# A change to a kernel

A Trainium2 kernel in Tile. Each change is traced through the code before it is run; then its result is given, and at the end why.

## The inputs

From the reference program:

~~~python
D_MODEL = 1024
BATCH = 1
SEQ = 512
DEPTH = 2
CHUNK = 64
Q_BLOCK = 128
N_MIXERS = 2
MEM_LEN = 256
MEM_WIDTH = D_MODEL // 4
MEM_HEADS = 4
MEM_HEAD_DIM = MEM_WIDTH // MEM_HEADS
TOKEN_WIDTH = D_MODEL - MEM_WIDTH
MIX_WIDTH = TOKEN_WIDTH + MEM_WIDTH
DIFF_HEAD_DIM = 64
DIFF_HEADS = TOKEN_WIDTH // (2 * DIFF_HEAD_DIM)
DIFF_PROJ = 3 * TOKEN_WIDTH + MEM_WIDTH
GLA_HEADS = 4
GLA_V_DIM = TOKEN_WIDTH // GLA_HEADS
GLA_K_DIM = GLA_V_DIM // 2
GLA_GATE_RANK = 16
GLA_GATE_TAU = 16.0
GLA_PROJ = 2 * GLA_HEADS * GLA_K_DIM + 2 * TOKEN_WIDTH + GLA_GATE_RANK + MEM_WIDTH
REL_BUCKETS = 32
REL_MAX_DIST = 128
D_FF = ((8 * D_MODEL // 3 + 127) // 128) * 128
CONV_WIDTH = 3
EPS = 1e-6
N_DIFF_LAYERS = (DEPTH + N_MIXERS - 1) // N_MIXERS
N_GLA_LAYERS = DEPTH // N_MIXERS
kernel_name = 'hybrid_diffattn_gla_memxattn_convffn'
_drawn_inputs = setup_inputs
def setup_inputs(seed: int = 0) -> dict:
    key = jax.random.key(seed)
    ks = jax.random.split(key, 21)
    f32 = jnp.float32
    def nrm(k, shape, scale):
        return jax.random.normal(k, shape, f32) * scale
    def gain(k, shape):
        return 1.0 + 0.05 * jax.random.normal(k, shape, f32)
    return {
        'x': nrm(ks[0], (BATCH, SEQ, D_MODEL), 1.0),
        'mem': nrm(ks[1], (BATCH, MEM_LEN, D_MODEL), 1.0),
        'rel_bias': nrm(ks[2], (REL_BUCKETS, DIFF_HEADS), 0.5),
        'attn_norm': gain(ks[3], (DEPTH, D_MODEL)),
        'ffn_norm': gain(ks[4], (DEPTH, D_MODEL)),
        'mem_norm': gain(ks[5], (DEPTH, D_MODEL)),
        'w_in_diff': nrm(ks[6], (N_DIFF_LAYERS, D_MODEL, DIFF_PROJ), D_MODEL ** -0.5),
        'diff_qk_norm': gain(ks[7], (N_DIFF_LAYERS, 2, DIFF_HEAD_DIM)),
        'diff_lambda': nrm(ks[8], (N_DIFF_LAYERS, 4, DIFF_HEAD_DIM), 0.1),
        'diff_out_norm': gain(ks[9], (N_DIFF_LAYERS, 2 * DIFF_HEAD_DIM)),
        'w_in_gla': nrm(ks[10], (N_GLA_LAYERS, D_MODEL, GLA_PROJ), D_MODEL ** -0.5),
        'gla_gate_w': nrm(ks[11], (N_GLA_LAYERS, GLA_GATE_RANK, GLA_HEADS * GLA_K_DIM), GLA_GATE_RANK ** -0.5),
        'gla_gate_b': nrm(ks[12], (N_GLA_LAYERS, GLA_HEADS * GLA_K_DIM), 0.1),
        'gla_out_norm': gain(ks[13], (N_GLA_LAYERS, GLA_V_DIM)),
        'w_mem_kv': nrm(ks[14], (DEPTH, D_MODEL, 2 * MEM_WIDTH), D_MODEL ** -0.5),
        'mem_qk_norm': gain(ks[15], (DEPTH, 2, MEM_HEAD_DIM)),
        'w_out': nrm(ks[16], (DEPTH, MIX_WIDTH, D_MODEL), MIX_WIDTH ** -0.5),
        'w_up': nrm(ks[17], (DEPTH, D_MODEL, 2 * D_FF), D_MODEL ** -0.5),
        'conv_w': nrm(ks[18], (DEPTH, CONV_WIDTH, 2 * D_FF), CONV_WIDTH ** -0.5),
        'conv_b': nrm(ks[19], (DEPTH, 2 * D_FF), 0.02),
        'w_down': nrm(ks[20], (DEPTH, D_FF, D_MODEL), D_FF ** -0.5),
    }
def setup_inputs(seed=0):
    import zlib
    import numpy as np
    out = dict(_drawn_inputs(seed))
    spreads = {}
    factors = {'mem_norm': 8.0,
     'gla_gate_b': 3.493,
     'gla_out_norm': 12.316,
     'mem_qk_norm': 8.0,
     'conv_b': 2.956}
    for name, (base, spread) in spreads.items():
        noise = np.random.default_rng([zlib.crc32(name.encode()), seed]).standard_normal(out[name].shape)
        drawn = base * np.exp(spread * noise) if base else spread * noise
        out[name] = __import__('jax').numpy.asarray(drawn.astype(out[name].dtype))
    for name, factor in factors.items():
        out[name] = (out[name] * factor).astype(out[name].dtype)
    return out
~~~

## The kernel

This version passes the check below. Parts that the changes do not touch are left out, as marked.

~~~python
import math
from bisect import bisect
from collections import deque
from contextlib import ExitStack
from itertools import cycle
import concourse.bass as bass
import concourse.tile as tile
from concourse import mybir
from concourse._compat import with_exitstack
F32 = mybir.dt.float32
F32R = mybir.dt.float32r
I32 = mybir.dt.int32
AF = mybir.ActivationFunctionType
ALU = mybir.AluOpType
AX = mybir.AxisListType
PSUM = bass.MemoryType.PSUM
DRAM = bass.MemoryType.DRAM
D = 1024
S = 512
KT = D // 128
NB = S // 128
MEM = 256
DFF = 2816
NJ = 2 * DFF // 128
EPS = 1e-6
LAM_INIT = 0.8 - 0.6 * math.exp(-0.3 * 0)
WTILE = 1024
HALVES = (6, 5)
XS = 36
WB = 6
TOGETHER = (((0, 2), (0, 0)), ((0, 3),), ((0, 1), (1, 1)), ((1, 2), (1, 0)), ((1, 3),))
NT = 3 * len(TOGETHER)
VNAMES = ('v0', 'v0', 'v2')
SCRIPT = """
    17.75 P0 3.9
    L0 a3 P1 8.45 a0 0.97
    L1 1.94 a1 T0
    L2 3.57 a2
    L3 T1 4.86 N2 V0 T2 N3 V1 12.33
    L4 P2 6.17 V2 T3
    L5 s0 T4 2.27 V3
    L6 P3 b1 V4 5.2 T5
    L7 T6 F0 7.14 b0
    L8 V5 T7 8.42 V6 s1 N5 N4 F1
    L9 V7 P4 b2 4.45 T8 T9 s2 3.0
    L10 V8 3.55 X P5 q0
    L11 b3 V9 T10 4.2
    L12 F2 V10 s3 T11 3.8 q1 k0
    L13 3.15 l0 V11 T12 3.65
    L14 F3 t0 3.3 V12 T13 t1 l1 3.9 T14 l2 t2 2.3 O k1 t3 s4 l3 v0 t4 V13 V14 t6 t5 1.3 t7 F4 v1 s5 F5 6.15 ! 4.55
"""
ORDER = (('v', 0), ('qk', 1), ('kv', 0), ('qk', 2), ('vm', 2), ('kv', 1))
GLA = ("""
    3.25 g q0 2.0
    z0
    z1
    z2 3.9
    z3 1.95 q1 6.7 E
""", """
    l0 6.85 t0 t3
    l1
    d0 t2 1.55 t1 11.5 t5 14.85 t7 t4 7.15 p0 9.85 k0 t6
    s0
    d1 S0 a0 v0 v1 a1 S1 p1 o0 o1
    s1 r0 k1 a2
    d2 a3 p2 8.85 S2 0.75 o2 S3 G0 k2 o3 r1
    s2 a4 6.5 a5 S4 2.6 G1 S5
    d3 p3 o4 1.95 f0 0.65 o5 14.95 f1 r2
    s3 f2 a6 G2 1.95 k3 X 3.25 a7 0.65 S6 o6 1.0 f3 S7 o7 r3 13.25 G3 f4 f5
""")
K8 = tuple(range(KT))
C4 = tuple(range(4))
PASS = ([[(0, (0, 1, 2)), (1, (0, 1, 2)), (2, (0, 1, 2)), (3, (0, 1, 2))],
         [(0, (3, 4, 6, 7, 5)), (1, (3, 4, 6, 7, 5)), (2, (3, 4, 6, 7, 5)), (3, (3, 4, 6, 7, 5))]],
        [[(0, (0, 1, 2, 6, 7)), (1, (0, 1, 2, 6, 7)), (2, (0, 1, 2, 6, 7)), (3, (0, 1, 2))],
         [(0, (3, 4, 5)), (1, (3, 4, 5)), (2, (3, 4, 5)), (3, (6, 7, 3, 4, 5))]])
def _pieces():
    plan = []
    def piece(key, name, i, ks, *ranges):
        plan.append((key, name, i, ks, ranges))
    for l in range(2):
        if l == 0:
            w = "w_in_diff"
            piece(("qk", 0), w, 0, K8, (0, 256), (768, 1024))
            for key in ORDER:
                if key[0] == "qk":
                    p = key[1]
                    piece(key, w, 0, K8, (256 * p, 256 * p + 256), (768 + 256 * p, 1024 + 256 * p))
                elif key[0] == "kv":
                    piece(key, "w_mem_kv", key[1], K8, (0, 512))
                elif key[0] == "vm":
                    p = key[1]
                    piece(key, w, 0, K8, (1536 + 256 * p, 1792 + 256 * p), (2304, 2560))
                else:
                    p = key[1]
                    piece(key, w, 0, K8, (1536 + 256 * p, 2048 + 256 * p))
        else:
            w = "w_in_gla"
            piece(("gm", 1), w, 0, K8, (2304, 2576))
            for c in range(5):
                piece(("g", c), w, 0, K8, (512 * c, min(512 * c + 512, 2304)))
        for i, part in enumerate(PASS[l]):
            for c, ks in part:
                piece(("o", l, i, c), "w_out", l, ks, (256 * c, 256 * c + 256))
        base = 0
        for nq in HALVES:
            for q in range(base, base + nq):
                piece(("ua", l, q), "w_up", l, K8, (256 * q, 256 * q + 256))
                piece(("ug", l, q), "w_up", l, K8, (DFF + 256 * q, DFF + 256 * q + 256))
            for c in range(4):
                piece(("dn", l, base, c), "w_down", l, tuple(range(2 * base, 2 * base + 2 * nq)),
                      (256 * c, 256 * c + 256))
            base += nq
    return plan
def _blocks():
    out = []
    for key, name, i, ks, ranges in _pieces():
        w = sum(b - a for a, b in ranges)
        step = WTILE // w
        out.append([(name, i, ks[j:j + step], ranges, w) for j in range(0, len(ks), step)])
    return out
class Filler:
    def __init__(self):
        self.q = deque()
        self.credit = 0.0
    def add(self, cost, fn):
        self.q.append((cost, fn))
    def mark(self, name):
        self.q.append((0.0, name))
    def _pop(self):
        cost, fn = self.q.popleft()
        if isinstance(fn, str):
            return fn
        fn()
        self.credit -= cost
        return None
    def fill(self, us):
        self.credit = min(self.credit, 0.0) + us
        while self.q and (self.credit > 0 or isinstance(self.q[0][1], str)):
            self._pop()
    def need(self, name):
        if any(fn == name for _, fn in self.q):
            credit = self.credit
            while self._pop() != name:
                pass
            self.credit = credit
    def flush(self):
        while self.q:
            self._pop()
        self.credit = 0.0
@with_exitstack
def trunk(ctx, tc, head_d, x_t, mem_t, wpack, cols_a_d, cols_d, conv_d, gate_d, rel_bias, diff_lambda, consts, onehot, out):
    nc = tc.nc
    mm = nc.tensor.matmul
    V, A, G = nc.vector, nc.scalar, nc.gpsimd
    perm = ctx.enter_context(tc.tile_pool(name="perm", bufs=1))
    xs = ctx.enter_context(tc.tile_pool(name="xs", bufs=1))
    wp = ctx.enter_context(tc.tile_pool(name="wp", bufs=2))
    cp = ctx.enter_context(tc.tile_pool(name="cp", bufs=4))
    ps = ctx.enter_context(tc.tile_pool(name="ps", bufs=2, space=PSUM))
    dr = ctx.enter_context(tc.tile_pool(name="dr", bufs=1, space=DRAM))
    ctx.enter_context(tc.manual_schedule(engines={mybir.EngineType.PE}))
    def bank(tag):
        return ps.tile([128, 512], F32, name=f"ps_{tag}", tag=tag)
    def xtile():
        return xs.tile([128, S], F32, name="xt", tag="xs", bufs=XS)
    def split_tiles(pool=None, tag="xs", bufs=XS):
        pool = pool or xs
        return (pool.tile([128, S], F32R, name=tag + "h", tag=tag, bufs=bufs),
                pool.tile([128, S], F32R, name=tag + "l", tag=tag, bufs=bufs))
    def small(name, bufs=None):
        return cp.tile([128, 16], F32, name=name, tag=name, bufs=bufs)
    def blk(b, w=128):
        return slice(w * b, w * b + w)
    C = perm.tile([128, 536], F32, name="C")[:, :512]
    ident = C[:, 0:128]
    MP, MF = C[:, 128:256].bitcast(I32), C[:, 256:384].bitcast(I32)
    ones = C[:, 384:512]
    eps = perm.tile([128, 1], F32, name="eps")
    V.memset(eps, EPS)
    def transpose(dst, src):
        n = src.shape[0]
        nc.tensor.transpose(dst, src, ident[:n, :n])
    def tables(name):
        tc.keep_in_program_order(A.preload_act_table_set(name))
    def newton(v, y, t):
        V.tensor_mul(t, y, y)
        V.scalar_tensor_tensor(t, t, -0.5, v, op0=ALU.mult, op1=ALU.mult)
        V.scalar_tensor_tensor(y, t, 1.5, y, op0=ALU.add, op1=ALU.mult)
    def rsqrt(src, n, inv, on_dve=False, y=None, later=False):
        v, t = small("rs_v")[:, :n], small("rs_t")[:, :n]
        y = small("rs_y")[:, :n] if y is None else y
        V.tensor_scalar(v, src, inv, EPS, op0=ALU.mult, op1=ALU.add)
        if on_dve:
# ... lines 195 to 197 left out
            newton(v, y, t)
        else:
            A.activation(y, src, AF.Ln, scale=inv, bias=eps)
            A.activation(y, y, AF.Exp, scale=-0.5)
# ... lines 202 to 204 left out
        return y
    plan, blocks, made = _pieces(), _blocks(), []
    at = [0]
    def split_weights(c, raw, hi, lo, pin=False):
        ins = A.copy(hi[:, c], raw[:, c])
        if pin:
            tc.keep_in_program_order(ins)
        V.tensor_sub(lo[:, c], raw[:, c], hi[:, c].bitcast(F32))
    def raw_tile():
        return wp.tile([128, WTILE], F32, name="raw", tag="raw", bufs=3)
    def load_raw(raw, n):
        nc.sync.dma_start(raw[:, :n], wpack[at[0], :, :n])
        at[0] += 1
        return raw
    order = [(i, len(b[2]), b[4]) for i, piece in enumerate(blocks) for b in piece]
    first_of = [sum(len(q) for q in blocks[:i]) for i in range(len(blocks) + 1)]
    done, raw_q = [0], deque()
    def ahead():
        while len(raw_q) < 3 and done[0] + len(raw_q) < len(order):
            _, n, w = order[done[0] + len(raw_q)]
            raw_q.append(load_raw(raw_tile(), n * w))
    def make_block(raws=None):
        i, n, w = order[done[0]]
        if raws is None:
            ahead()
            raw = raw_q.popleft()
        else:
            raw = raws.pop(0)
        done[0] += 1
        while len(made) <= i:
            made.append([])
        hi, lo = (wp.tile([128, WTILE], F32R, name=t, tag=t, bufs=WB) for t in ("whi", "wlo"))
# ... lines 237 to 241 left out
    def weights(key, by_block=False):
        i = used[0]
        assert plan[i][0] == key, (plan[i][0], key)
        limit = first_of[i] + WB if by_block else first_of[min(i + 2, len(plan))]
        while done[0] < min(max(limit, first_of[i + 1]), len(order)):
            make_block()
        used[0] += 1
        parts, made[i] = made[i], None
        return parts
    def freed(i, k):
        if k in [sum(len(b[2]) for b in blocks[i][:j + 1]) - 1 for j in range(len(blocks[i]))] and done[0] < len(order):
            make_block()
    def split(hi, lo, src, gain):
        A.activation(hi, src, AF.Copy, scale=gain)
        V.scalar_tensor_tensor(lo, src, gain, hi.bitcast(F32), op0=ALU.mult, op1=ALU.subtract)
    F = Filler()
    def gemm(sh, sl, nb, key, w, evac, hook=None, late=False):
        got, open_ = [], {}
        piece = [q[0] for q in plan].index(key)
        def unit(b, k0, k1):
            if not got:
                got.extend(weights(key, True))
            if k0 == 0:
                open_[b] = bank("lg" if late and b > 1 else "mm")[:, :w]
            p = open_[b]
            for k in range(k0, k1):
                hi, lo = got[k]
                mm(p, sh[k][:, blk(b)], hi, start=k == 0, stop=False)
                mm(p, sh[k][:, blk(b)], lo, start=False, stop=False)
                mm(p, sl[k][:, blk(b)], hi, start=False, stop=k == KT - 1)
                if b == nb - 1:
                    freed(piece, k)
            if k1 == KT:
                if hook is not None and b == 0:
                    hook()
                evac(b, open_.pop(b))
        units = [(b, k) for b in range(nb) for k in range(0, KT, 2)]
        if late:
            units.sort(key=lambda u: u[0] == nb - 1 or u[1] == KT - 2)
        for b, k in units:
            F.add(6 * w / 2370.0, lambda b=b, k=k: unit(b, k, k + 2))
    def product(p, parts, n, pairs, ids=None):
        ids = range(len(parts)) if ids is None else ids
        first, last = (ids[0], ids[-1]) if len(ids) == len(parts) else (0, len(parts) - 1)
        for i in ids:
            (hi, lo), (bh, bl) = parts[i], pairs[i]
            mm(p, hi[:, blk(n)], bh, start=i == first, stop=False)
            mm(p, hi[:, blk(n)], bl, start=False, stop=False)
            mm(p, lo[:, blk(n)], bh, start=False, stop=i == last)
    xT = [None] * KT
    xh, xl = [None] * KT, [None] * KT
    xres = dr.tile([KT, 128, S], F32, name="xres")
    bias_d = dr.tile([6, 640], F32, name="bias_d")
    cols_a = perm.tile([128, 32], F32, name="cols_a")
    cols = perm.tile([128, 26], F32, name="cols")
    cv = [perm.tile([128, 4, NJ], F32, name=f"cv{l}") for l in range(2)]
    nlam = perm.tile([128, 1], F32, name="nlam")
    kmT = [None, perm.tile([128, 2, MEM], F32, name="kmT1")]
    vm = [None, perm.tile([128, 2, MEM], F32, name="vm1")]
    r_x = perm.tile([128, 3, 4], F32, name="r_x")
    r_mem = perm.tile([128, 2], F32, name="r_mem")
    def col(i, t=cols):
        return t[:, i:i + 1]
# ... lines 305 to 312 left out
    def group_norm(pool, y, nb, ng, d, on_dve=False):
        ss = small("ss")
        for b in range(0, nb, 2):
            sq = xtile()[:, :2 * ng * d]
            A.activation(sq, y[:, b:b + 2].rearrange("p b n -> p (b n)"), AF.Square)
            V.reduce_sum(ss[:, b * ng:(b + 2) * ng], sq.rearrange("p (g d) -> p g d", d=d), axis=AX.X)
        r = rsqrt(ss[:, :nb * ng], nb * ng, 1.0 / d, on_dve)
        yv = y.rearrange("p b (g d) -> p (b g) d", d=d)
        V.tensor_mul(yv, yv, r.unsqueeze(2).to_broadcast([128, nb * ng, d]))
    def bias_rows(rb, oh, bs):
        for c in (slice(0, 512), slice(512, 640)):
            n = c.stop - c.start
            p = bank("lg")
            mm(p[:6, :n], rb, oh[:, c], start=True, stop=True)
            V.tensor_copy(bs[c.start // 512], p[:6, :n])
    def lam(lv, lp):
        l2 = small("l2", 1)[:, :2]
        lv4 = lv.rearrange("p (a c b) -> p a c b", a=2, c=2)
        V.tensor_mul(lp, lv4[:, :, 0], lv4[:, :, 1])
        V.reduce_sum(l2, lp, axis=AX.X)
        A.activation(l2, l2, AF.Exp)
        V.scalar_tensor_tensor(nlam, l2[:, 1:2], -LAM_INIT, l2[:, 0:1], op0=ALU.add, op1=ALU.subtract)
    tables("natural_log_exp_and_others")
    memT = [xtile() for _ in range(4)]
    first = [bank("mm"), bank("mm"), bank("sm"), bank("sm")]
    def squares(src, acc):
        sq = xtile()
        A.activation(sq, src, AF.Square)
        if acc[0] is not None:
            V.tensor_add(sq, sq, acc[0])
        acc[0] = sq
    def token_rsqrt(tag, sq, nb, y, on_dve=False):
        p = bank(tag)
        for b in range(nb):
            mm(p[:, b:b + 1], sq[:, blk(b)], ones[:, 0:1], start=True, stop=True)
        return rsqrt(p[:, :nb], nb, 1.0 / D, on_dve, y=y)
    def small_vectors():
        for c in (c_dq, c_mq(0), c_mq(1)):
            V.tensor_scalar_mul(c, c, 0.125)
        V.tensor_scalar_mul(c_do, c_do, 1.0 - LAM_INIT)
        for t in range(3):
            V.tensor_scalar_mul(c_go(t), c_go(t), 0.5)
        lam(lv, xtile()[:, 0:128].rearrange("p (a b) -> p a b", a=2))
    E = mybir.EngineType
    load = nc.sync.dma_start
    with tc.tile_pool(name="ini", bufs=1) as ip, tc.manual_schedule(engines={E.Activation, E.DVE, E.Pool, E.SP}):
        idle = ip.tile([128, 512], F32, name="idle")
        rb = ip.tile([32, 6], F32, name="rb")
        oh = ip.tile([32, 640], F32, name="oh")
        bs = xtile()[:6], xtile()[:6, :128]
        lv = xtile()[:, :256]
        G.memset(idle, 0.0)
        p = bank("tp")
        for n in (512, 320):
            mm(p[:, :n], idle[:, 0:128], idle[:, :n], start=True, stop=True)
        raws = [ip.tile([128, WTILE], F32, name=f"raw{i}") for i in range(4)]
        for t in (blk(0, S // 2), blk(1, S // 2)):
            A.dma_start(raws[0][:, t], wpack[0, :, t])
        head = ip.tile([128, 32 + S], F32, name="head")
# ... lines 372 to 379 left out
        at[0] = 4
# ... lines 381 to 389 left out
        def operands(k):
            if k % 2 == 0:
                split_w[0] = [wp.tile([128, WTILE], F32R, name=n, tag=n, bufs=WB) for n in ("whi", "wlo")]
# ... lines 393 to 395 left out
            if k == 0:
# ... lines 397 to 399 left out
                for t in (blk(0, S // 2), blk(1, S // 2)):
                    split(xh[0][:, t], xl[0][:, t], xT[0][:, t], col(0, head))
            else:
                split(xh[k], xl[k], xT[k], col(k, head))
                split_weights(c, raws[k // 2], hi, lo)
# ... lines 405 to 407 left out
        for k in range(KT):
            if k + 1 < KT:
                operands(k + 1)
            if k == 0:
                second.append(load_raw(raws[0], WTILE))
            if k == 4:
                bias_rows(rb, oh, bs)
            if k == KT - 2:
                for j in range(4):
                    if j == 3:
                        token_rsqrt("lg", acc[0], NB, r_x[:, 0])
                    make_block(second)
                weights(("qk", 0), True)
                small_vectors()
                for c in range(2):
                    load(bias_d[:, 512 * c:min(512 * c + 512, 640)], bs[c])
            hi, lo = parts[k]
            terms = (xh[k], hi), (xh[k], lo), (xl[k], hi)
            full, left, right = slice(0, S), blk(0, S // 2), blk(1, S // 2)
            todo = [(b, i, full) for b in range(NB) for i in range(3)]
            if k == 0:
                todo = [(0, 0, left), (1, 0, left), (0, 0, right), (1, 0, right)] + sorted(
                    [u for u in todo if u[:2] not in ((0, 0), (1, 0))], key=lambda u: u[1])
            for b, i, t in todo:
                xp, w = terms[i]
                mm(first[b][:, t], xp[:, blk(b)], w[:, t], start=k == 0 and i == 0 and t is not right,
                   stop=k == KT - 1 and i == 2)
    load(C[:, 0:384], consts[:, 0:384])
    for i in range(4):
        load(memT[i], mem_t[i])
    for l in range(2):
        load(cv[l].rearrange("p a b -> p (a b)"), conv_d[l])
    mem_acc = [None]
    def mem_squares():
        for i in range(4):
            squares(memT[i], mem_acc)
        sq = mem_acc[0]
        V.tensor_add(sq[:, 0:256], sq[:, 0:256], sq[:, 256:512])
    def mem_kv(l):
        hs, ls = [None] * KT, [None] * KT
        km = [None]
        def operands(ks=range(KT)):
            if l == 0 and km[0] is None:
                mem_squares()
            if km[0] is None:
                km[0] = xtile().rearrange("p (b n) -> p b n", b=2)
            for k in ks:
                if k % 2 == 0:
                    mh, ml = split_tiles()
                c = blk(k % 2, 256)
                hs[k], ls[k] = mh[:, c], ml[:, c]
                split(hs[k], ls[k], memT[k // 2][:, c], c_mem(l, k))
        def ev(b, p):
            A.activation(km[0][:, b], p[:, :256], AF.Copy, scale=r_mem[:, b:b + 1])
            A.activation(vm[l][:, b], p[:, 256:], AF.Copy, scale=r_mem[:, b:b + 1])
        def keys(tag="lg"):
            F.need(f"kv{l}")
            p = bank(tag)
            for hp in range(2):
                for b in range(2):
                    transpose(p[:, 256 * hp + 128 * b:256 * hp + 128 * b + 128], km[0][:, b, blk(hp)])
            A.activation(kmT[l].rearrange("p a b -> p (a b)"), p, AF.Copy, scale=c_mk(l))
        gemm(hs, ls, 2, ("kv", l), 512, ev,
             (lambda: token_rsqrt("lg", mem_acc[0], 2, r_mem)) if l == 0 else None)
        F.add(0.0, lambda: group_norm(None, km[0], 2, 4, 64))
        F.mark(f"kv{l}")
        return operands, keys
    class MemAttn:
        def __init__(self, pool, l, qm, mix, on_dve):
            self.pool, self.l, self.qm, self.mix, self.on_dve = pool, l, qm, mix, on_dve
            self.live = {}
        def norm(self):
            group_norm(self.pool, self.qm, NB, 4, 64, self.on_dve)
        def queries(self):
            self.qT = [xtile() for _ in range(2)]
            for hp in range(2):
                p = bank("tp")
                for b in range(NB):
                    transpose(p[:, blk(b)], self.qm[:, b, blk(hp)])
                A.activation(self.qT[hp], p, AF.Copy, scale=c_mq(self.l))
        def logits(self, *blocks):
            banks = [(bank(tag), bank(tag)) for _, tag in zip(blocks, ("lg", "sm") if self.l else ("lg", "tp"))]
            for b, pl in zip(blocks, banks):
                for hp in range(2):
                    for j in range(2):
                        hh = blk(j, 64)
                        mm(pl[j][:, blk(hp, 256)], self.qT[hp][hh, blk(b)], kmT[self.l][hh, hp], start=True, stop=True)
            for b, pl in zip(blocks, banks):
                self.softmax(b, pl)
        def softmax(self, b, pl):
            sm, rc = small("smm")[:, :4], small("rcm")[:, :4]
            for j in range(2):
                nm = small("nmm")
                V.tensor_reduce(nm[:, :2], pl[j].rearrange("p (a b) -> p a b", a=2), axis=AX.X, op=ALU.max,
                                        negate=True)
                pe = xtile()
                for hp in range(2):
                    A.activation(pe[:, blk(hp, 256)], pl[j][:, blk(hp, 256)], AF.Exp, bias=nm[:, hp:hp + 1],
                                 accum_out=sm[:, 2 * j + hp:2 * j + hp + 1])
                V.reciprocal(rc[:, blk(j, 2)], sm[:, blk(j, 2)])
                pv = pe.rearrange("p (a b) -> p a b", a=2)
                V.tensor_mul(pv, pv, rc[:, blk(j, 2)].unsqueeze(2).to_broadcast([128, 2, 256]))
                self.live[2 * b + j] = pe
        def turn(self, u):
            pe = self.live[u]
            pt = bank("tp")
            for t in range(4):
                transpose(pt[:, blk(t)], pe[:, blk(t)])
            pT = xtile()
            (V.tensor_copy if self.l or u % 2 == 0 else A.copy)(pT, pt)
            self.live[u] = pT
        def values(self, pair, tag="sm"):
            if pair == 0:
                self.out = [split_tiles() if self.l else split_tiles(self.pool, "mx", 4) for _ in range(2)]
            po = bank(tag)
            for b in range(2):
                pT = [self.live.pop(2 * (2 * pair + b) + j) for j in range(2)]
                for hp in range(2):
                    for kb in range(2):
                        for j in range(2):
                            mm(po[blk(j, 64), blk(2 * hp + b)], vm[self.l][:, kb, blk(2 * hp + j, 64)],
                               pT[j][:, blk(2 * hp + kb)], start=kb == 0, stop=kb == 1)
            for hp in range(2):
                mh, ml = self.out[hp]
                split(mh[:, blk(pair, 256)], ml[:, blk(pair, 256)], po[:, blk(hp, 256)], 1.0)
            if pair == 1:
                self.mix[6:] = self.out
    def do(script, doing):
        for what in script.split():
            if what[0].isdigit():
                F.fill(float(what))
            else:
                doing[what[0]](int(what[1:] or 0))
    def diff_layer(pool, mix, acc):
        r = r_x[:, 0]
        qm = pool.tile([128, NB, MEM], F32, name="qm", bufs=1)
        kmT[0] = pool.tile([128, 2, MEM], F32, name="kmT0", bufs=1)
        vm[0] = pool.tile([128, 2, MEM], F32, name="vm0", bufs=1)
        vm1 = pool.tile([128, NB, 256], F32, name="v0", bufs=1)
        vv = pool.tile([128, NB, 512], F32, name="vv", bufs=1)
        vs = [vv[:, :, 0:256], vv[:, :, 256:512], vm1]
        qk = {}
        def halves(d0, d1):
            def ev(b, p):
                A.activation(d0[:, b], p[:, :256], AF.Copy, scale=r[:, b:b + 1])
                A.activation(d1[:, b], p[:, 256:], AF.Copy, scale=r[:, b:b + 1])
            return ev
        def project_qk(pr):
            qk[pr] = (pool.tile([128, NB, 256], F32, name="qs", bufs=1),
                      pool.tile([128, NB, 256], F32, name="ks", bufs=1))
            gemm(xh, xl, NB, ("qk", pr), 512, halves(*qk[pr]))
            F.mark(f"qk{pr}")
        heads, pairs, scales = {}, {}, {}
        def norms(pr, i):
            F.need(f"qk{pr}")
            group_norm(pool, qk[pr][i], NB, 4, 64)
        def prepare(h):
            pr, j = divmod(h, 2)
            t2 = []
            for src, g, nm in zip(qk[pr], (c_dq, c_dk), ("qT", "kT")):
                dst = pool.tile([128, S], F32, name=nm, bufs=3)
                p = bank("tp")
                for b in range(NB):
                    transpose(p[:, blk(b)], src[:, b, blk(j)])
                A.activation(dst, p, AF.Copy, scale=g)
                t2.append(dst)
            if j == 0:
                pairs[pr] = dict(s2=small("smd").rearrange("p (m b) -> p m b", b=8), nm=small("nmd"), rc=small("rcd"))
            heads[h] = dict(q=t2[0], k=t2[1], v=vs[pr], j=j, left=NB)
        live = {}
        def members(t):
            pr, s = divmod(t, len(TOGETHER))
            out, at = [], 0
            for j, i in TOGETHER[s]:
                out.append((2 * pr + j, i, 4 * j + i, at))
                at += 128 * (i + 1)
            return pr, out, at
        def bias(h):
            bt = heads[h]["bt"] = pool.tile([128, S], F32, name="bt", bufs=2)
            src = bass.AP(tensor=bias_d.tensor, offset=bias_d[h].offset + 1, ap=[[1, 128], [1, 512]])
            nc.sync.dma_start(bt, src)
            G.memset(bt[0:64, 0:64], -1e30)
        def logits(t, tag="lg"):
            pr, group, _ = members(t)
            P = pairs[pr]
            s2, nm, rc = P["s2"], P["nm"], P["rc"]
            for h, _, _, _ in group:
                if "bt" not in heads[h]:
                    bias(h)
            pls = bank(tag), bank(tag)
            for h, i, _, at in group:
                nk = 128 * (i + 1)
                cuts = (0, nk) if i == 0 else (0, nk // 2, nk)
                for k0, k1 in zip(cuts, cuts[1:]):
                    for m in range(2):
                        hh = blk(m, 64)
                        mm(pls[m][:, at + k0:at + k1], heads[h]["q"][hh, blk(i)], heads[h]["k"][hh, k0:k1],
                           start=True, stop=True)
            e = xtile(), xtile()
            for m in range(2):
                for h, i, g, at in group:
                    c = slice(at, at + 128 * (i + 1))
                    n1 = nm[:, 8 * m + g:8 * m + g + 1]
                    V.tensor_tensor_reduce(
                        out=e[m][:, c], in0=pls[m][:, c], in1=heads[h]["bt"][:, 127 + 128 * i::-1], scale=-1.0,
                        scalar=1e38, op0=ALU.add, op1=ALU.min, accum_out=n1)
                    A.activation(e[m][:, c], e[m][:, c], AF.Exp, scale=-1.0, bias=n1,
                                              accum_out=s2[:, m, g:g + 1])
            ids = sorted(g for _, _, g, _ in group)
            step = max(ids[-1] - ids[0], 1)
            b, lr = slice(ids[0], ids[-1] + 1, step), slice(8 + ids[0], 9 + ids[-1], step)
            V.reciprocal(rc[:, b], s2[:, 1, b])
            V.scalar_tensor_tensor(rc[:, lr], rc[:, b], nlam, s2[:, 0, b], op0=ALU.mult, op1=ALU.mult)
            for _, i, g, at in group:
                c = slice(at, at + 128 * (i + 1))
                V.scalar_tensor_tensor(e[1][:, c], e[1][:, c], rc[:, 8 + g:9 + g], e[0][:, c],
                                                    op0=ALU.mult, op1=ALU.add)
            live[t] = e[1]
        def turn(t):
            _, _, n = members(t)
            pt = bank("tp")
            for c in range(0, n, 128):
                transpose(pt[:, c:c + 128], live[t][:, c:c + 128])
            wT = xtile()
            A.copy(wT[:, :n], pt[:, :n])
            live[t] = wT
        def values(t):
            pr, group, _ = members(t)
            wT = live.pop(t)
            for h, i, _, at in group:
                H = heads[h]
                if "po" not in H:
                    F.need(VNAMES[pr])
                    H["po"] = bank("sm")
                for kb in range(i + 1):
                    mm(H["po"][:, blk(i)], wT[:, at + 128 * kb:at + 128 * kb + 128], H["v"][:, kb, blk(H["j"])],
                       start=kb == 0, stop=kb == i)
                H["left"] -= 1
                if H["left"] == 0:
                    output(h, pairs[pr]["s2"][:, 0, 4 * H["j"]:4 * H["j"] + NB])
        def output(h, s0):
            po = heads[h]["po"]
            rs, ss, sq = small("rs0")[:, :NB], small("ss")[:, :NB], xtile()
            V.reciprocal(rs, s0)
            for b in range(NB):
                A.activation(sq[:, blk(b)], po[:, blk(b)], AF.Square, scale=rs[:, b:b + 1],
                                     accum_out=ss[:, b:b + 1])
            y, close = rsqrt(ss, NB, 1.0 / 128, later=True)
            def scale():
                close()
                V.tensor_mul(rs, rs, y)
                o = heads[h]["o"] = pool.tile([128, NB, 128], F32, name="o", bufs=2)
                V.tensor_mul(o, po.rearrange("p (b d) -> p b d", d=128),
                                     rs.unsqueeze(2).to_broadcast([128, NB, 128]))
            scales[h] = scale
        def finish(h):
            p = bank("tp")
            for b in range(NB):
                transpose(p[:, blk(b)], heads[h]["o"][:, b])
            mh, ml = split_tiles()
            split(mh, ml, p, c_do)
            mix[h] = (mh, ml)
        qk[0] = (pool.tile([128, NB, 256], F32, name="qs", bufs=1),
                 pool.tile([128, NB, 256], F32, name="ks", bufs=1))
        ev = halves(*qk[0])
        for b in range(NB):
            ev(b, first[b])
        norms(0, 0)
        norms(0, 1)
        ma = MemAttn(pool, 0, qm, mix, False)
        ops, keys = [None] * 2, [None] * 2
        for key in ORDER:
            if key[0] == "qk":
                project_qk(key[1])
            elif key[0] == "kv":
                ops[key[1]], keys[key[1]] = mem_kv(key[1])
            elif key[0] == "vm":
                gemm(xh, xl, NB, key, 512, halves(vs[key[1]], qm))
                F.mark(f"v{key[1]}")
            else:
                gemm(xh, xl, NB, key, 512, lambda b, p: A.activation(
                    vv[:, b], p, AF.Copy, scale=r[:, b:b + 1]))
                F.mark(f"v{key[1]}")
        out_proj(0, mix, 0, None)
        last = []
        doing = {
            "L": logits, "M": lambda i: logits(i, "tp"), "T": turn, "V": values, "P": prepare, "F": finish,
            "N": lambda i: norms(i // 2, i % 2), "a": lambda i: ops[0]((2 * i, 2 * i + 1)),
            "b": lambda i: ops[1]((2 * i, 2 * i + 1)), "k": lambda i: keys[i]("sm"),
            "q": lambda i: ma.queries() if i else (F.need("v2"), ma.norm()),
            "l": lambda i: ma.logits(i), "t": ma.turn, "v": lambda i: ma.values(i, "sm"),
            "s": lambda i: scales.pop(i)(), "X": lambda i: load_x(x_t),
            "O": lambda i: last.append(out_proj(0, mix, 1, acc, 5)), "!": lambda i: F.flush()}
        do(SCRIPT, doing)
        last[0]()
        F.flush()
    def gla_layer(pool, mix, acc):
        r = r_x[:, 2]
        qm = pool.tile([128, NB, MEM], F32, name="qm", bufs=1)
        q = pool.tile([128, NB, 384], F32, name="q", bufs=1)
        k = pool.tile([128, NB, 384], F32, name="k", bufs=1)
        v = pool.tile([128, NB, 768], F32, name="gv", bufs=1)
        rr = pool.tile([128, NB, 768], F32, name="rr", bufs=1)
        gl = pool.tile([128, NB, 16], F32, name="gl", bufs=1)
        gl3, gw3 = split_tiles()
        gl3, gw3 = gl3[:96], gw3[:96, :384]
        rq, rh = small("rq", 2), small("rh", 1)
        def scales():
            token_rsqrt("sm", acc[0], NB, r_x[:, 2], True)
            V.tensor_scalar_mul(rq[:, :NB], r, 96.0 ** -0.5)
            V.tensor_scalar_mul(rh[:, :NB], r, 0.5)
        def copy(dst, src, b, sc=r):
            A.activation(dst, src, AF.Copy, scale=sc[:, b:b + 1])
        def ev_gl(b, p):
            copy(gl[:, b], p[:, :16], b)
            copy(qm[:, b], p[:, 16:], b)
        def ev_r(b, p, off, w):
            th = xtile()[:, :w]
            d = rr[:, b, off:off + w]
            A.activation(th, p, AF.Tanh, scale=rh[:, b:b + 1])
            copy(d, p, b)
            V.scalar_tensor_tensor(d, th, 1.0, d, op0=ALU.add, op1=ALU.mult)
        def ev0(b, p):
            copy(q[:, b], p[:, :384], b, rq)
            copy(k[:, b, :128], p[:, 384:], b)
        def ev1(b, p):
            copy(k[:, b, 128:], p[:, :256], b)
            copy(v[:, b, :256], p[:, 256:], b)
        gemm(xh, xl, NB, ("gm", 1), 272, ev_gl, scales, True)
        F.flush()
        gemm(xh, xl, NB, ("g", 0), 512, ev0)
        gemm(xh, xl, NB, ("g", 1), 512, ev1)
        F.mark("qk")
        gemm(xh, xl, NB, ("g", 2), 512, lambda b, p: copy(v[:, b, 256:], p, b))
        F.mark("v")
        gemm(xh, xl, NB, ("g", 3), 512, lambda b, p: ev_r(b, p, 0, 512))
        F.mark("r0")
        gemm(xh, xl, NB, ("g", 4), 256, lambda b, p: ev_r(b, p, 512, 256))
        F.mark("r1")
        ma = MemAttn(pool, 1, qm, mix, True)
        G.memset(gl3.bitcast(F32), 1.0)
        G.memset(gl3[32:64].bitcast(F32), 0.0)
        gw = xtile()[:96, :384]
        G.memset(gw, 0.0)
        for b in range(3):
            load(gw[32 * b:32 * b + 17], gate_d)
        A.copy(gw3, gw)
        V.tensor_sub(gw3[64:96], gw[64:96], gw3[64:96].bitcast(F32))
        def turn_gate(i):
            p = bank("tp")
            for b in range(NB):
                transpose(p[:16, blk(b)], gl[:, b])
            A.copy(gl3[0:16], p[:16])
            A.copy(gl3[64:80], p[:16])
            V.tensor_sub(gl3[32:48], p[:16], gl3[0:16].bitcast(F32))
        keep = xtile()[:96]
        G.memset(keep, 1.0)
        G.memset(keep.rearrange("p (c n) -> p c n", n=64)[:, :, 0:1], 0.0)
        sums = [None] * 4
        def decay_sums(h):
            pz = bank(("lg", "sm")[h % 2])
            mm(pz[:96], gw3[:, blk(h, 96)], gl3, start=True, stop=True)
            t, la = xtile()[:96], xtile()[:96]
            A.activation(t, pz[:96], AF.Abs)
            A.activation(t, t, AF.Exp, scale=-1.0)
            A.activation(t, t, AF.Ln, bias=1.0)
            V.scalar_tensor_tensor(la, pz[:96], 0.0, t, op0=ALU.min, op1=ALU.subtract)
            sums[h] = pool.tile([96, S], F32, name=f"gs{h}", bufs=1)
            V.tensor_tensor_scan(sums[h], keep, la, 0.0, op0=ALU.mult, op1=ALU.add)
        do(GLA[0], {
            "g": turn_gate, "q": lambda i: ma.queries() if i else ma.norm(), "z": decay_sums,
            "E": lambda i: tables("exp_and_others"), "t": ma.turn, "l": lambda i: ma.logits(2 * i, 2 * i + 1),
            "v": lambda i: ma.values(i)})
        egs = [xtile()[:96] for _ in range(2)]
        ie, ed, qi, ke, ki = (xtile()[:96] for _ in range(5))
# ... lines 783 to 800 left out
        def products(h):
            eg = egs[h % 2].rearrange("p (b c n) -> p b c n", b=NB, c=2)
            hs = blk(h, 96)
            pq, pk = bank("tp"), bank("tp")
            for b in range(NB):
                transpose(pq[:96, blk(b)], q[:, b, hs])
            for b in range(NB):
                transpose(pk[:96, blk(b)], k[:, b, hs])
            x = qx[h] = pool.tile([96, NB, 192], F32, name="qx", bufs=2)
# ... lines 810 to 816 left out
        def scores(h):
            pp = bank("lg")
            for b in range(NB):
                mm(pp[:, blk(b)], ke[:, blk(b)], qi[:, blk(b)], start=True, stop=True)
            V.copy_predicated(sv, MF.unsqueeze(1).to_broadcast([128, NB, 128]),
                              pp.rearrange("p (b n) -> p b n", b=NB))
        def past_scores(h, b2):
            pp = bank("lg")
            for b in (2 * b2, 2 * b2 + 1):
                mm(pp[:, blk(b % 2, 192)], ki[:, blk(b)], qx[h][:, b], start=True, stop=True)
            pv = pp[:, :384].rearrange("p (b c n) -> p b c n", b=2, c=3)
            V.copy_predicated(
                sv[:, 2 * b2:2 * b2 + 2].rearrange("p b (c n) -> p b c n", c=2),
                MP.rearrange("p (c n) -> p c n", c=2).unsqueeze(1).to_broadcast([128, 2, 2, 64]), pv[:, :, 0:3:2])
            A.copy(sv[0:64, 2 * b2:2 * b2 + 2, 64:128], pv[0:64, :, 1])
        def turn_keys(h):
            pt = bank("tp")
            for b in range(3):
                transpose(pt[:, blk(b, 96)], ed[:, blk(b)])
            kd[h] = pool.tile([128, 3, 96], F32, name="kd", bufs=1)
            A.copy(kd[h].rearrange("p b d -> p (b d)"), pt[:, :288])
        state = {}
        def states(h, b2):
            if h:
                F.need("v")
            p = bank("lg")
            bs = (0, 1) if b2 == 0 else (2,)
            for b in bs:
                mm(p[:96, blk(b % 2, 192)], kd[h][:, b], v[:, b, blk(h, 192)], start=True, stop=True)
            for b in bs:
                sl = p[:96, blk(b % 2, 192)]
                sn = pool.tile([96, 192], F32, name="st", bufs=4)
                if b == 0:
                    V.tensor_copy(sn, sl)
                else:
                    V.scalar_tensor_tensor(sn, state[b - 1], e2[h][:, b:b + 1], sl, op0=ALU.mult, op1=ALU.add)
                state[b] = sn
        def outputs(h, b2):
            hv = blk(h, 192)
            if b2 == 0:
                o_[h] = pool.tile([128, NB, 192], F32, name="go", bufs=2)
            po = bank("sm")
            for b in (2 * b2, 2 * b2 + 1):
                oc = blk(b % 2, 192)
                mm(po[:, oc], s[:, blk(b)], v[:, b, hv], start=True, stop=b == 0)
                if b:
                    mm(po[:, oc], qx[h][:, b, 0:128], state[b - 1], start=False, stop=True)
            A.copy(o_[h][:, 2 * b2:2 * b2 + 2].rearrange("p b d -> p (b d)"), po[:, :384])
        rn = {}
        def norm(h):
            ss = small("ss")[:, :NB]
            for b in range(0, NB, 2):
                sq = xtile()[:, :384]
                A.activation(sq, o_[h][:, b:b + 2].rearrange("p b n -> p (b n)"), AF.Square)
                V.reduce_sum(ss[:, b:b + 2], sq.rearrange("p (g d) -> p g d", d=192), axis=AX.X)
            rn[h] = rsqrt(ss, NB, 1.0 / 192, True, y=small("rs0")[:, :NB])
        def gate(h):
            F.need(f"r{h // 2}")
            for b in range(NB):
                hv = rr[:, b, blk(h, 192)]
                V.scalar_tensor_tensor(hv, o_[h][:, b], rn[h][:, b:b + 1], hv, op0=ALU.mult, op1=ALU.mult)
        def finish(t):
            p = bank("tp")
            for b in range(NB):
                transpose(p[:, blk(b)], rr[:, b, blk(t)])
            mh, ml = split_tiles()
            split(mh, ml, p, c_go(t % 3))
            mix[t] = (mh, ml)
        do(GLA[1], {
            "d": decays, "p": products, "s": scores, "a": lambda i: past_scores(i // 2, i % 2), "k": turn_keys,
            "S": lambda i: states(i // 2, i % 2), "o": lambda i: outputs(i // 2, i % 2), "r": norm, "G": gate,
            "f": finish, "X": lambda i: (load_x(xres), out_proj(1, mix, 0, None)), "t": ma.turn, "l": lambda i: ma.logits(2 * i, 2 * i + 1),
            "v": lambda i: ma.values(i)})
        F.flush()
    def load_x(src):
        for k in range(KT):
            xT[k] = xtile()
            nc.sync.dma_start(xT[k], src[k])
    def update(n, p, gain, acc):
        V.tensor_add(xT[n], xT[n], p)
        if gain is None:
            return
        xh[n], xl[n] = split_tiles()
        split(xh[n], xl[n], xT[n], gain(n))
        squares(xT[n], acc)
    def out_proj(l, mix, part, acc, late=None):
        got, kk = {}, dict(PASS[l][part])
        turns = cycle(("mm", "mm", "sm", "sm") if late is not None else ("mm", "sm") if acc else ("mm",))
        def unit(n, i):
            c, ks = n // 2, kk[n // 2]
            if i == 0:
                if c not in got:
                    got[c] = weights(("o", l, part, c))
                got["p", n] = bank(next(turns))
            p = got["p", n]
            product(p, got[c], n % 2, [mix[k] for k in ks], (i,))
            if i == len(ks) - 1:
                update(n, p, None if acc is None else (lambda k: c_ffn(l, k)), acc)
        def give(units):
            for u in units:
                F.add(0.65, lambda u=u: unit(*u))
        units = [(2 * c + n, i) for c, ks in PASS[l][part] for n in range(2) for i in range(len(ks))]
        if late is None:
            return give(units)
        early = [u for u in units if u[0] < 4 and kk[u[0] // 2][u[1]] != late]
        if l == 0:
            early.sort(key=lambda u: u[1] >= 2)
        give([u for u in early if u[0] < 3])
        return lambda: give([u for u in early if u[0] == 3] + [u for u in units if u not in early])
    def ffn(pool, l, acc):
        rB = pool.tile([128, S], F32, name="rB", bufs=1)
        us = [pool.tile([128, S + 128], F32, name=f"u{i}", bufs=1)[:, :S + 2] for i in range(4)]
# ... lines 929 to 931 left out
        def up(parts, n):
            i = nu[0]
            nu[0] += 1
            p = bank("mm" if i % 4 < 2 else "sm")
            product(p, parts, n, list(zip(xh, xl)))
            return p, us[i % 4]
        def conv(p, u, j):
            V.tensor_mul(u[:, 2:], p, rB)
            c = pool.tile([128, S], F32, name="cvo", bufs=6)
            A.activation(c, u[:, 2:], AF.Identity, scale=cv[l][:, 2, j:j + 1], bias=cv[l][:, 3, j:j + 1])
            V.scalar_tensor_tensor(c, u[:, 1:S + 1], cv[l][:, 1, j:j + 1], c, op0=ALU.mult, op1=ALU.add)
            V.scalar_tensor_tensor(c, u[:, 0:S], cv[l][:, 0, j:j + 1], c, op0=ALU.mult, op1=ALU.add)
            return c
        def row_scales(sq):
            p = bank("tp")
            (one, _), (hi, lo) = split_tiles(), split_tiles()
            G.memset(one[:, :128].bitcast(F32), 1.0)
# ... lines 949 to 958 left out
        for half, nq in enumerate(HALVES):
            mids = []
            for q in range(base, base + nq):
                wa = weights(("ua", l, q))
                wg = None
                for n in range(2):
                    ua = up(wa, n)
                    wg = wg or weights(("ug", l, q))
                    ug = up(wg, n)
                    if q == 0 and n == 0:
# ... lines 969 to 972 left out
                    V.tensor_mul(ca, ca, cg)
                    mh, ml = split_tiles() if len(mids) < 5 else split_tiles(pool, "mid", 18)
                    A.copy(mh, ca)
                    V.tensor_sub(ml, ca, mh.bitcast(F32))
# ... lines 977 to 981 left out
            for c in range(4):
                pn = bank("lg"), bank("tp")
                parts = weights(("dn", l, base, c))
                for n in range(2):
                    product(pn[n], parts, n, mids)
                for n in range(2):
                    if last and l == 1 and c == 3 and n == 1:
# ... lines 989 to 991 left out
                        continue
                    update(2 * c + n, pn[n], (lambda k: c_attn(1, k)) if last and l == 0 else None, acc2)
                    if last and l == 0:
                        nc.sync.dma_start(xres[2 * c + n], xT[2 * c + n])
# ... lines 996 to 1000 left out
    for l in range(2):
        with tc.tile_pool(name=f"at{l}", bufs=2) as pool:
            mix = [None] * 8
            sums, acc = acc, [None]
            if l == 0:
                diff_layer(pool, mix, acc)
            else:
                gla_layer(pool, mix, sums)
                out_proj(1, mix, len(PASS[1]) - 1, acc)
                F.flush()
        with tc.tile_pool(name=f"ff{l}", bufs=2) as pool:
# ... lines 1012 to 1015 left out
    same = (i[:, None] // 64) == (i[None, :] // 64)
# ... lines 1017 to 1028 left out
def kernel(**inputs):
# ... lines 1030 to 1037 left out
    def wide(a, n):
        return a.reshape(n, 128).T
    blocks = [b for piece in _blocks() for b in piece]
    wpack = np.zeros((len(blocks), 128, WTILE), np.float32)
    for i, (name, l, ks, ranges, w) in enumerate(blocks):
        t = f[name][l].reshape(-1, 128, f[name].shape[-1])[list(ks)]
        t = np.concatenate([t[:, :, a:b] for a, b in ranges], axis=-1)
# ... lines 1045 to 1065 left out
    for name, a in layouts.items():
        a = np.ascontiguousarray(a)
        arrays[f"in_{name}_dram"] = a
        args.append(nc.dram_tensor(f"in_{name}_dram", a.shape, mybir.dt.from_np(a.dtype),
                                   kind="ExternalInput").ap())
    args.append(nc.dram_tensor("out_0_dram", (KT, 128, S), F32, kind="ExternalOutput").ap())
# ... lines 1072 to 1076 left out
~~~

## The check

Each version is built for the chip and then run in the instruction-level simulator with its race detector on. The run must end, and the outputs must be finite and agree with the reference within bounds. A version can fail by a data race, a semaphore race, a deadlock, NaN or inf, wrong values, a read of memory that it has not written, or a refusal by the build. The simulator fills memory that was never written with NaN and refuses most reads of bytes that still belong to an earlier tile. Tile gives a tile its slot at its first write; tiles of one tag take their slots in the order in which the code first writes them, while other ready work may be reordered; a deadlock over slots is found when the kernel is built.

## Change 1, to the kernel above

~~~diff
--- before.py
+++ after.py
@@ -33,21 +33,19 @@
 VNAMES = ('v0', 'v0', 'v2')
 SCRIPT = """
     17.75 P0 3.9
-    L0 a3 P1 8.45 a0 0.97
-    L1 1.94 a1 T0
-    L2 3.57 a2
-    L3 T1 4.86 N2 V0 T2 N3 V1 12.33
-    L4 P2 6.17 V2 T3
-    L5 s0 T4 2.27 V3
-    L6 P3 b1 V4 5.2 T5
-    L7 T6 F0 7.14 b0
-    L8 V5 T7 8.42 V6 s1 N5 N4 F1
+    L0 M1 a3 3.4 P1 5.05 a0 0.97
+    1.94 a1 T0
+    L2 M3 a2 3.57
+    T1 4.86 N2 V0 T2 N3 V1 12.33
+    L4 P2 6.17 V2 T3 P3 2.27 T4
+    L5 M6 s0 V3 b1 2.6 V4 2.6 T5
+    L7 M8 3.5 T6 F0 3.64 b0
+    V5 T7 8.42 V6 s1 N5 N4 F1
     L9 V7 P4 b2 4.45 T8 T9 s2 3.0
-    L10 V8 3.55 X P5 q0
-    L11 b3 V9 T10 4.2
-    L12 F2 V10 s3 T11 3.8 q1 k0
-    L13 3.15 l0 V11 T12 3.65
-    L14 F3 t0 3.3 V12 T13 t1 l1 3.9 T14 l2 t2 2.3 O k1 t3 s4 l3 v0 t4 V13 V14 t6 t5 1.3 t7 F4 v1 s5 F5 6.15 ! 4.55
+    L10 M11 V8 3.55 X b3 V9 P5 q0 T10 4.2
+    L12 M13 V10 s3 3.8 F2 T11 q1 k0
+    3.15 V11 T12 3.65
+    L14 m0 3.3 F3 V12 T13 t0 t1 l1 3.9 T14 t2 2.3 O k1 t3 s4 l3 v0 t4 V13 V14 t6 t5 1.3 t7 F4 v1 s5 F5 6.15 ! 4.55
 """
 ORDER = (('v', 0), ('qk', 1), ('kv', 0), ('qk', 2), ('vm', 2), ('kv', 1))
 GLA = ("""
@@ -485,8 +483,8 @@
                 for b in range(NB):
                     transpose(p[:, blk(b)], self.qm[:, b, blk(hp)])
                 A.activation(self.qT[hp], p, AF.Copy, scale=c_mq(self.l))
-        def logits(self, *blocks):
-            banks = [(bank(tag), bank(tag)) for _, tag in zip(blocks, ("lg", "sm") if self.l else ("lg", "tp"))]
+        def logits(self, *blocks, tags=None):
+            banks = [(bank(tag), bank(tag)) for _, tag in zip(blocks, tags or (("lg", "sm") if self.l else ("lg", "tp")))]
             for b, pl in zip(blocks, banks):
                 for hp in range(2):
                     for j in range(2):
@@ -695,7 +693,8 @@
             "N": lambda i: norms(i // 2, i % 2), "a": lambda i: ops[0]((2 * i, 2 * i + 1)),
             "b": lambda i: ops[1]((2 * i, 2 * i + 1)), "k": lambda i: keys[i]("sm"),
             "q": lambda i: ma.queries() if i else (F.need("v2"), ma.norm()),
-            "l": lambda i: ma.logits(i), "t": ma.turn, "v": lambda i: ma.values(i, "sm"),
+            "l": lambda i: ma.logits(*((1, 2) if i == 1 else (i,))), "m": lambda i: ma.logits(i, tags=("tp",)),
+            "t": ma.turn, "v": lambda i: ma.values(i, "sm"),
             "s": lambda i: scales.pop(i)(), "X": lambda i: load_x(x_t),
             "O": lambda i: last.append(out_proj(0, mix, 1, acc, 5)), "!": lambda i: F.flush()}
         do(SCRIPT, doing)
~~~

### Trace

1. The diff, hunk by hunk.
- `SCRIPT`: logits steps 1, 3, 6, 8, 11, 13 become `M`, which calls `logits(i, "tp")` and so takes two `tp` banks instead of `lg`. Each is issued beside its neighbouring `L`. `P3`, `T4`, `F2`, `T11`, `F3`, `t0`, `b3`, `V9` and some fills move; `l0` becomes `m0`, and `l2` disappears. PSUM tags `tp` and `lg`, tags `xs`, `qT`, `kT`, `bt`, `qs`, `ks`, `o` and the Filler order are touched.
- `MemAttn.logits`: a new `tags` keyword.
- `doing`: `l1` now means blocks 1 and 2; new key `m` passes `tags=("tp",)`.

2. Is the script complete? The L/M numbers are 0 to 14 once each, and T0–T14, V0–V14, P0–P5, s0–s5 and F0–F5 each appear once. Key `M` already stands in `doing`. Every T follows its logits and every V its T (V8 after `T8`, V9 after `T9`, V11 after `T11`).

3. Do the heads exist at each logits call? `TOGETHER` for pr 0 gives t=0 and 1 head 0 only, t=2 heads 0 and 1. M1 before `P1` needs only head 0, which `P0` made. L2 and M3 follow `P1`. L5 and M6 need head 2 (`P2`). L7 and M8 need head 3, and `P3` is now on the L4 line. L10 and M11 need head 4 (`P4`); L12 and M13 need head 5 (`P5`). No KeyError.

4. Slots of `qT`/`kT` (bufs=3) and `bt` (2). P3 takes head 0's slot, last read by L2. P4 takes head 1's (last L4), P5 takes head 2's (last L7). For `bt`: head 2 at L5 takes head 0's (last L2), head 3 at L7 takes head 1's (last L4), head 4 at L10 takes head 2's, head 5 at L12 takes head 3's (last L9). All the freeing reads are issued earlier.

5. Filler against `qs`/`ks` (bufs=1). A 512-wide unit costs 6·512/2370 = 1.296. The queue is v0 16 units, qk1 16, kv0 8, qk2 16, vm2 16, kv1 8, then `out_proj`. Before P1 the fills are 17.75+3.9+3.4 = 25.05, which pops 20 units: v0 plus all of qk1's block 0. Its evacuation writes the new `qs` before P1 reads the old one. Does that hang? The evacuation waits on ScalarE for the slot, and holds one `mm` bank. PE's next work is P1's transposes into `tp`, which do not depend on that bank; they finish, the old `qs` is released, and the evacuation follows. ScalarE's order is not manual here (`tc.manual_schedule(engines={mybir.EngineType.PE})`), so P1's copies can pass it. Closed. The old script had the same shape before P3, with 62.21 filled = 48 units, two qk2 blocks pending. The new P3 comes at 59.94, 47 units, one complete block and part of a second, so there is less pressure.

6. Operands of kv0 and kv1. kv0 begins after 32 units, 41.48. All of a3, a0, a1, a2 precede the fill total 36.58. kv1 begins after 72 units, 93.33. The total at `3.55` is 93.97, so unit 73 pops before `b3`; that unit uses k=0,1, which `b0` made. The 4.2 fill reaching k=6,7 comes after `b3`. No `None` operand.

7. `F2` is later: does `out_proj` part 0 read `mix[2]` first? The total before F2 is 101.97, 79 units; kv1 ends at unit 80 (103.70). The first `out_proj` unit comes in the 3.15 fill, after F2. Part 1 uses `mix[3]` first: part 0 costs 24·0.65 = 15.6, ending at 119.3; the total reaches 119.57 only at `1.3`, after F3, and `O` is issued before that. `need("v2")` at q0 finds v2 already popped.

8. PSUM `tp` deadlock: after an M, a T waits for one of the two banks and a P for both until the TTR reads them. The TTR needs `bt` and two `xs` slots, so the question is whether slots can depend on PE work behind the blocked transpose. M3 is the tight place: xh/xl 16, memT 4, mem_acc 1, km 1, three operand pairs 6, e of t=1, wT0: 30. L2's pair makes 32, then 31; M3's pair 33, then 32; a2 makes 34; T1's wT 35, under `XS = 36`. V0 then frees one. N2's squares are transient. Fits.

9. The other tight place, L10/M11: xh/xl 16, memT[3] 1, km0 and km1 2, b pairs 6, mix 4, wT8 and wT9: 31. L10 reaches 33, M11 34. Even were a slot short, the next PE work is V8, which needs no `tp`. X wants 8 more, but 73 units are issued before X, so every vm2 matmul reading xh/xl is already ahead on PE and frees 16. Then b3 and V9's `sq` follow. Closed. M1, M6, M8 and M13 have fewer live tiles (M6 about 26, M13 about 26).

10. `sm` banks and `o`. V5 needs head 0's bank: `s0` precedes. V7 needs head 1's: `s1` precedes. V10 needs head 2's: `s2`. V12 needs head 3's, and `s3` precedes; k0's bank is freed by the `kmT` copy. `o` has two slots: `s3` runs before `F2`, but F1 freed head 1's, so heads 2 and 3 fit.

11. Memory attention. m0 zips `(0,)` with `("tp",)`: one pair. q1 and k0 precede it. `l1` gives `(1, 2)` the `lg` and `tp` pairs; L14's `lg` pair is freed by TTR, and T13, t0, t1 release `tp` by copies. l3 yields `(3,)` on `lg`. live[0..1] come from m0, 2..5 from l1, 6..7 from l3; t0–t3 precede v0, t4–t7 precede v1. Slots at l1: xT 8, mix 8, qT 2, km1 1, wT13 and e14 2, pT 2, four pe: 27, then l3 makes at most 29. `smm`, `rcm`, `nmm` have four buffers, and softmax consumes them without PE. Fits.

12. Legality and same-bank accesses: `tp` banks are [128, 512] F32 like `lg`; matmuls into a bank are closed groups (`start=True, stop=True`) on disjoint columns, so clearing bits, which the Trainium skill's PSUM page describes for a whole bank and quadrant, loses no partial sum. Cross-engine waits on a bank are Tile's.

13. Left out: parts of `rsqrt` and `make_block`, hence the delayed `close` and weight details. `rs0` and `ss` have four buffers, and only q0's norm is added between V9 and s3; no conflict shows.

14. Weighing: no fault was found. The riskiest new access is M3's `e` tiles in `xs` together with both `tp` banks; the count 35 against `XS = 36` closes it. The remaining doubt is slot order on paths not printed. The forecast is a pass.

Verdict before the run: it passes the check (chance of passing: 88 in 100).

### Result

The version passed the check. It also gave the right result on a Trainium2 chip.

## Why change 1 passed

A near version deadlocked:

~~~text
DeadlockException: Deadlock detected!
Tile whi_1294 (needed by I-1296, InstTensorCopy from kernel.py::204) is waiting for a slot of tag 'whi' (without tag= or offset=, a tile's tag is its name) of pool 'wp' (bufs=6); all of that tag's slots are held by whi_1006, whi_1018, whi_1030, whi_879, whi_891, whi_994.
Tile raw_1298 (needed by I-1299, InstDMACopy from kernel.py::211) is waiting for a slot of tag 'raw' (without tag= or offset=, a tile's tag is its name) of pool 'wp' (bufs=3); all of that tag's slots are held by raw_1010, raw_1022, raw_1034.
[cut]
~~~

From that version to this one:

~~~diff
--- before.py
+++ after.py
@@ -36,11 +36,14 @@
     L0 M1 a3 3.4 P1 5.05 a0 0.97
     1.94 a1 T0
-    L2 M3 a2 3.57 T1 4.86 N2 V0 T2 N3 V1 12.33
-    L4 P2 6.17 V2 T3
-    L5 M6 s0 3.5 T4 V3 b1 V4 P3 3.97 T5
-    L7 M8 3.5 T6 F0 3.64 b0 V5 T7 8.42 V6 s1 N5 N4 F1
+    L2 M3 a2 3.57
+    T1 4.86 N2 V0 T2 N3 V1 12.33
+    L4 P2 6.17 V2 T3 P3 2.27 T4
+    L5 M6 s0 V3 b1 2.6 V4 2.6 T5
+    L7 M8 3.5 T6 F0 3.64 b0
+    V5 T7 8.42 V6 s1 N5 N4 F1
     L9 V7 P4 b2 4.45 T8 T9 s2 3.0
     L10 M11 V8 3.55 X b3 V9 P5 q0 T10 4.2
-    L12 M13 V10 s3 3.8 F2 T11 q1 k0 3.15 V11 T12 3.65
+    L12 M13 V10 s3 3.8 F2 T11 q1 k0
+    3.15 V11 T12 3.65
     L14 m0 3.3 F3 V12 T13 t0 t1 l1 3.9 T14 t2 2.3 O k1 t3 s4 l3 v0 t4 V13 V14 t6 t5 1.3 t7 F4 v1 s5 F5 6.15 ! 4.55
 """
~~~

The tightest place is `P3` against pair 2's projection. `qs` and `ks` have `bufs=1`, so no qk2 block can leave its `mm` bank until `P3`, the last reader of pair 1, has transposed head 3. `ps` has `bufs=2`, so two finished blocks may wait; a third opened before `P3` cannot get a bank. PE keeps program order through `tc.manual_schedule(engines={mybir.EngineType.PE})`, so `P3` cannot pass it.

A 512-wide unit costs 1.296. Here the fills before `P3` sum to 59.94: 47 units, of which 40 are v0, qk1 and kv0 and 7 are qk2. Block 0 is finished and block 1 is open. The old script summed to 62.21: 48 units, exactly two blocks.

The near version put `3.5` before `P3` with `L5 M6 s0 3.5 T4 V3 b1 V4 P3`: 63.44, 49 units. Unit 49 opens the third block, its bank waits for `P3`, and `P3` stands behind it. The message's six held `whi` slots fit this: likely qk2's four and vm2's first two, since qk2 frees its weights only in block 3. The message names the weight slots, not the `mm` bank; its tail is cut. The rule comes from the code. `P3 2.27 T4` keeps the count at 47.

The trace in hindsight. The forecast was right. Step 5 decided it: it counted 47 units before `P3` against the old 48 and named the in-order hazard. It did not state the limit, two `mm` banks and therefore 48 units, and step 14 ranked the `xs` count above it.

No step's conclusion is proved false. The fill sums 25.05, 59.94, 93.97 and 101.97, their 20, 47, 73 and 79 units, and the slot sums 30, 31 and 27 all add up. Steps 8 and 9 each count one `km` tile too early: a tile takes its slot at its first write, `km0` is first written by kv0's block 0 evacuation (unit 36, after M3) and `km1` by kv1's (unit 76, after M11), so 30 and 31 are at least one too high, on the safe side.

The pass settles step 14's doubt about slot order for this build. Step 13 rested on left-out parts of `rsqrt` and `make_block`.

To carry over. When moving filler time or a consumer in an in-order PE script, count the units issued before the consumer that releases a single-buffered destination, and check that the blocks opened ahead of it and waiting on it, finished or not, never outnumber the accumulator banks.
